# A change to a kernel

A Trainium2 kernel in raw Bass. Each change is traced through the code before it is run; then its result is given, and at the end why.

## The inputs

From the reference program:

~~~python
D_MODEL = 1024
BATCH = 1
SEQ = 256
DEPTH = 1
HEAD_DIM = 64
N_HEADS = 4
BRANCH_W = N_HEADS * HEAD_DIM
N_BRANCH = 4
Q_BLOCK = 128
CMP_BLOCK = 32
SEL_BLOCK = 64
SEL_TOPK = 16
NSA_WINDOW = 512
SWA_WINDOW = 128
SWA_KV_HEADS = 2
RET_CHUNK = 128
RMS_EPS = 1e-6
LN_EPS = 1e-5
NEG_INF = -1e30
TINY = 1e-30
FORCED_SCORE = 1e4
IN_WIDTHS = (
    BRANCH_W, 6 * HEAD_DIM, 3 * N_HEADS, BRANCH_W,
    BRANCH_W, SWA_KV_HEADS * HEAD_DIM, SWA_KV_HEADS * HEAD_DIM, BRANCH_W,
    BRANCH_W, BRANCH_W, BRANCH_W, BRANCH_W,
    BRANCH_W, BRANCH_W, BRANCH_W, BRANCH_W,
)
IN_W = sum(IN_WIDTHS)
IN_OFFSETS = tuple(int(v) for v in np.cumsum(IN_WIDTHS)[:-1])
DEPTH_2 = 2
N_A_LAYERS = DEPTH_2 // 2
N_B_LAYERS = DEPTH_2 - N_A_LAYERS
CONV_WIDTH = 31
DIFF_HEADS = 8
DIFF_HEAD_DIM = 64
DIFF_V_DIM = 2 * DIFF_HEAD_DIM
ROT_DIM = DIFF_HEAD_DIM // 4
ROPE_THETA = 500000.0
MEM_TOKENS = 256
MEM_HEADS = 4
MEM_HEAD_DIM = D_MODEL // MEM_HEADS
SUBLN_EPS = 1e-5
def setup_inputs(seed=0):
    out = dict(first_inputs(seed))
    for name, value in second_inputs(seed + 1).items():
        if name != "x":
            out[name + "_2"] = value
    return out
def setup_inputs(seed=0):
    import zlib
    import numpy as np
    out = dict(_drawn_inputs(seed))
    spreads = {}
    factors = {'b_ada': 3.063,
     'norm_g': 3.098,
     'cmp_pos': 8.0,
     'sink': 8.0,
     'norm_mix_2': 3.468,
     'norm_mem_2': 8.0,
     'norm_ffn_2': 3.117,
     'norm_final_2': 2.963,
     'conv_b_pw1_2': 5.93,
     'conv_ln_g_2': 2.907,
     'conv_ln_b_2': 5.5,
     'conv_b_pw2_2': 3.209,
     'kv_norm_2': 4.857,
     'diff_lambda_k1_2': 4.685,
     'diff_lambda_k2_2': 5.248,
     'diff_subln_g_2': 6.195}
    for name, (base, spread) in spreads.items():
        noise = np.random.default_rng([zlib.crc32(name.encode()), seed]).standard_normal(out[name].shape)
        drawn = base * np.exp(spread * noise) if base else spread * noise
        out[name] = jnp.asarray(drawn.astype(out[name].dtype))
    for name, factor in factors.items():
        out[name] = (out[name] * factor).astype(out[name].dtype)
    return out
~~~

## The kernel

This version passes the check below. Parts that the changes do not touch are left out, as marked.

~~~python
from contextlib import ExitStack
import numpy as np
import concourse.bass as bass
from concourse import mybir
F32 = mybir.dt.float32
F32R = mybir.dt.float32r
I32 = mybir.dt.int32
ALU = mybir.AluOpType
ACT = mybir.ActivationFunctionType
AX = mybir.AxisListType
P = 128
D = 1024
S = 256
NT = S // P
KT = D // P
HD = 64
NH = 4
BW = NH * HD
CMP = 32
NC = S // CMP
TAPS = 31
# ... lines 22 to 27 left out
CK, CN = 4, 512
# ... lines 29 to 56 left out
    first = np.zeros((P, FIRST_W), np.float32)
# ... lines 58 to 79 left out
    at = ("shift", "scale", "gate").index(name) * D + n * CN
    return [(pieces, nk, (name, n, f)) for f, (pieces, nk, _) in zip(range(0, KT, CK), chunks(ada, KT, [(at, CN)]))]
def weight_plan(w):
# ... lines 83 to 90 left out
    def even(m, tiles=KT):
# ... lines 92 to 95 left out
    gate = modulation(ada, "gate", 0) + modulation(ada, "gate", 1)
# ... lines 97 to 102 left out
    for i in ORDER:
        gates, branches = ([[(m, tiles, c)] for c in range(0, D, CN)] for m, tiles in ((w["w_merge"][0, i], KT), (w["w_br"][0, i], BW // P)))
# ... lines 105 to 129 left out
        even(d, tiles=FT)
# ... lines 131 to 152 left out
        self.k, self.name, self.eng = k, name, eng
        self.n, self.met, self.last, self.chunk, self.logs = 0, {}, None, 0, False
    def tells(self, sem, *events):
        self.n += 1
        self.last = At(self.name, self.n, sem, self.k.counted(sem, 1))
        self.mark(*events)
        return self.k.sem(sem), 1
# ... lines 160 to 164 left out
    def wait_ge(self, *events):
        if self.k.dry:
            return
        for e in events:
            at = self.k.told[e] if isinstance(e, (str, tuple)) else e
            if at is not None and self.met.get(at.line, 0) < at.n:
                self.eng.wait_ge(self.k.sem(at.sem), at.value)
                self.met[at.line] = at.n
class Ring:
    def __init__(self, name, tensors):
        self.name, self.tensors, self.at, self.keys = name, tensors, {}, []
    def take(self, key):
        if key not in self.at:
            self.at[key] = len(self.keys)
            self.keys.append(key)
        return self.of(key)
    def of(self, key):
        return self.tensors[self.at.get(key, 0) % len(self.tensors)]
    def free(self, key):
        return ("free", self.name, key)
    def before(self, key):
        i = self.at.get(key, 0) - len(self.tensors)
# ... lines 187 to 193 stand in the diff
        return ("taken", self.name, chunk)
    def free(self, chunk):
        return ("taken", self.before, chunk) if self.before else None
class Kernel:
    N_RAW, N_SPLIT = 4, 3
    def __init__(self, nc, ctx, w, out):
        self.nc, self.ctx, self.w, self.out = nc, ctx, w, out
        self.told, self.sems, self.dry = {}, {}, True
        self.plan = weight_plan(w)
        self.split = [i for i, (_, _, into) in enumerate(self.plan) if into is None]
        self.whole_weights = {into: i for i, (_, _, into) in enumerate(self.plan) if into}
        self.arena()
        self.at = self.base
        self.layout()
    def arena(self):
        size = 212224
        t = self.nc.alloc_sbuf_tensor("arena", [P, size // 4], F32)
        self.base = -(-(self.nc.sbuf_base - size) // 32) * 32
        self.top = self.base + size - 64
    def sb(self, name, shape, dt=F32, at=None):
        n = -(-4 * int(np.prod(shape[1:])) // 32) * 32
        if at is None:
            at, self.at = self.at, self.at + n
# ... lines 217 to 225 stand in the diff
        if name not in self.st:
            self.stat_at += n
            assert self.stat_at <= 728, self.stat_at
            self.st[name] = self.stats[:, self.stat_at - n:self.stat_at]
        return self.st[name]
    def tell(self, event, at):
        if self.dry:
            self.told[event] = at
# ... lines 234 to 249 left out
    def begin(self, dry):
# ... lines 251 to 253 left out
        self.pe, self.vec, self.act, self.pool, self.sp = (
            Lane(self, name, eng) for name, eng in zip(("pe", "vec", "act", "pool", "sp"), engines))
    def layout(self):
        w = self.w
        self.limit = self.top - 4 * FIRST_W
        self.common = self.sb("common", [P, COMMON_W])
        self.ident, self.ones, self.causal, self.invfreq, self.half = (
            self.common[:, at:at + n] for at, n in (COMMON[name] for name in ("ident", "ones", "causal", "invfreq", "half")))
        self.X, self.HN = self.sb("X", [P, NT, D]), self.sb("HN", [P, NT, D])
        self.gains_at = self.at
        self.gains = [self.sb(f"gain{i}", [P, D]) for i in range(2)]
        self.stats, self.stat_at, self.st = self.sb("stats", [P, 728]), 0, {}
        h = self.pair("H", KT)
        names = ["first", "merged", "conv", "ln", "mem0", "ffn0", "kv", "q", "att", "mem1", "ffn1"]
        ops = {name: Operand(name, h, before) for before, name in zip([None, *names], names)}
        self.H_first, self.H_merged, self.H_conv, self.H_ln, self.H_kv, self.H_q, self.H_att = (
            ops[name] for name in ("first", "merged", "conv", "ln", "kv", "q", "att"))
        self.H_mem, self.H_ffn = ([ops[f"{name}{layer}"] for layer in range(2)] for name in ("mem", "ffn"))
        self.w_raw = [self.sb(f"w_raw{i}", [P, CK * CN]) for i in range(self.N_RAW)]
        self.w_high = [self.sb(f"w_high{i}", [P, CK * CN], F32R) for i in range(self.N_SPLIT)]
        self.w_low = [self.sb(f"w_low{i}", [P, CK * CN], F32R) for i in range(self.N_SPLIT)]
        self.vector_rows, self.vector_cols = self.sb("vector_rows", [N_VECTOR_ROWS, P]), self.sb("vector_cols", [P, N_VECTOR_ROWS])
        at, self.vcol = 0, {}
        for name, (*_, n) in VECTORS.items():
            self.vcol[name] = self.vector_cols[:, at:at + n]
            at += n
        self.two_roots, self.neg_lam, self.c_silu = self.stat("two roots", 2 * NT), self.stat("neg lambda", 1), self.stat("c silu", KT)
# ... lines 281 to 284 left out
        self.product = Ring("product", [bank(f"product{i}") for i in range(4)])
        self.small = Ring("small", [bank(f"small{i}") for i in range(4)])
        common_end = self.at
        self.layout_condition()
        self.at = self.after_gate
        self.layout_branches()
        self.limit = self.top - 8 * KT * S
        self.mem_op = Operand("mem", self.pair("mem", KT, at=self.limit))
        self.at = common_end
# ... lines 294 to 300 left out
        self.gate = self.sb("gate", [P, D])
        self.after_gate = self.at
        self.c_row, self.cond_rows, self.cond_cols = self.sb("c_row", [KT, P]), self.sb("cond_rows", [3 * KT, P]), self.sb("cond_cols", [P, 3 * KT])
        self.scaled_x, self.whole = self.sb("scaled_x", [P, NT, D]), self.sb("whole", [P, CK, S])
# ... lines 305 to 330 left out
        self.part, self.sink = self.v_c[:, 0, :], self.sb("sink_row", [P, NH])
    def layout_second(self):
# ... lines 333 to 337 left out
        self.conv_in, self.conv_out = self.sb("conv_in", [P, KT, TAPS - 1 + S]), self.sb("conv_out", [P, KT, S])
        self.taps, self.tap_rows = self.sb("taps", [P, KT, TAPS]), self.sb("tap_rows", [TAPS, D])
        self.glu, self.diagonals = self.ring("glu", 2, [P, 2, S]), self.ring("diagonal", 4, [P, 4, P])
        self.mean_of, self.diag_root = self.sb("mean_of", [P, P]), self.sb("diag_root", [P, NT, P])
        self.variance = self.sb("ln_variance", [P, S])
        self.at = after_kv
        self.vals, self.attended = self.sb("vals", [P, NT, D]), self.sb("attended", [P, NT, D])
        self.q_t, self.k_t = self.sb("q_t", [P, DH, S]), self.sb("k_t", [P, DH, S])
        self.diff_rings = self.ring("drows", 4, [P, 512]), self.ring("dturned", 2, [P, 512])
        self.at = after_kv
        self.memory_rings = self.ring("mrows", 3, [P, 512]), self.ring("mturned", 2, [P, 512])
        self.q_mem = self.sb("q_mem", [P, KT, S])
        o = self.pair("o_mem", KT)
        self.o_mem = [Operand(f"o_mem{layer}", o) for layer in range(2)]
        self.at = after_junk
# ... lines 353 to 358 stand in the diff
    tasks, active, fill = list(tasks), [], iter(fill)
    while tasks or active:
        if ahead:
            next(fill, None)
        for task in list(active):
            if next(task, "end") == "end":
                active.remove(task)
        if tasks and len(active) < limit:
# ... lines 367 to 371 left out
    drain(fill)
# ... lines 373 to 375 left out
    while more or any(tasks or active for tasks, _, active in queues):
        for tasks, limit, active in queues:
# ... lines 378 to 385 left out
def drain(gen):
    for _ in gen:
        pass
# ... lines 389 to 391 left out
def chunk_view(k, t, i):
    pieces, nk, _ = k.plan[i]
    n = sum(n for _, n in pieces)
    return t[:, 0:nk * n].rearrange("p (k n) -> p k n", k=nk)
def act_split(k, n):
    if n < len(k.split):
        i, j = k.split[n], n % k.N_SPLIT
        k.act.wait_ge(("weights", i), ("multiplied", n - k.N_SPLIT) if n >= k.N_SPLIT else None)
        k.act.eng.activation(chunk_view(k, k.w_high[j], i), chunk_view(k, k.w_raw[i % k.N_RAW], i), ACT.Copy).then_inc(
            *k.act.tells("weights_high", ("weights high", i)))
def vec_split(k, n):
    if n < len(k.split):
        i, j = k.split[n], n % k.N_SPLIT
        raw, high, low = (chunk_view(k, t, i) for t in (k.w_raw[i % k.N_RAW], k.w_high[j], k.w_low[j]))
        k.vec.wait_ge(("weights high", i), ("weights", i), ("multiplied", n - k.N_SPLIT) if n >= k.N_SPLIT else None)
        k.vec.eng.tensor_tensor(low, raw, high.bitcast(F32), ALU.subtract).then_inc(*k.vec.tells("weights_low", ("weights low", i)))
        if i + 1 < len(k.plan) and k.plan[i + 1][2] and k.plan[i + 1][2][0] == "gate":
            vec_modulation(k, *k.plan[i + 1][2])
def vec_modulation(k, name, n, first):
    V, i = k.vec, k.whole_weights[name, n, first]
    raw, total = chunk_view(k, k.w_raw[i % k.N_RAW], i), k.sums_of[name][:, n * CN:(n + 1) * CN]
    V.wait_ge("c silu", ("weights", i), "gate bias" if name == "gate" else None)
# ... lines 414 to 429 left out
def pe_block(k, key, x, tiles, items, order=None, inside={}, early={}):
    pe = k.pe
    for b in range(1 + max(i[0] for i in items)):
        k.product.take((key, b))
    if order is None:
        order = [(first, items) for first in range(0, tiles, CK)]
    else:
        order = [(first, [i for i in items if i[0] in mine]) for first, mine in order]
    started = set()
    for step, (first, part) in enumerate(order):
        i = pe.chunk
        pe.chunk += 1
        high, low = (chunk_view(k, t[i % k.N_SPLIT], k.split[i]) for t in (k.w_high, k.w_low))
        pe.wait_ge(("weights low", k.split[i]), x.ready(first // CK))
        n = 0
        for b, off, t, col, w in part:
            bank = k.product.of((key, b))
            if b not in started:
                pe.wait_ge(k.product.before((key, b)))
            for j, kt in enumerate(range(first, min(first + CK, tiles))):
                for xs, ws in ((x.low, high), (x.high, low), (x.high, high)):
                    if t is None:
                        a, r, wide = ws[:, j, col:col + P], xs[:, kt, :], S
                    else:
                        a, r, wide = xs[:, kt, t * P:(t + 1) * P], ws[:, j, col:col + w], w
                    mm = pe.eng.matmul(bank[:, off:off + wide], a, r, start=b not in started, stop=True, skip_group_check=True)
                    started.add(b)
                    n += 1
                    if (step, n) in early:
                        mm.then_inc(*pe.tells("products", early[step, n]))
                    if (step, n) in inside:
                        inside[step, n]()
        mm.then_inc(*pe.tells("products", ("products", key, step), ("products", key), ("multiplied", i), x.taken(first // CK)))
        yield step
# ... lines 464 to 469 stand in the diff
    return pe_block(k, key, x, KT, [(2 * n + t, 0, t, 0, CN) for n in range(2) for t in range(NT)],
                    [(first, (2 * n, 2 * n + 1)) for first in range(0, KT, CK) for n in range(2)], inside)
def pe_turn(k, key, src, cols, *ready):
    bank = k.small.take(key)
    k.pe.wait_ge(*ready, k.small.before(key))
    for i, c in enumerate(cols):
        tr = k.pe.eng.transpose(bank[:, i * P:(i + 1) * P], src[:, c:c + P], k.ident)
    tr.then_inc(*k.pe.tells("turned", ("turned", key)))
def turned_views(k, key, x, tile0, t, n=CK):
    at = slice(tile0, tile0 + n)
    hi, lo = (v[:, at, t * P:(t + 1) * P] for v in (x.high, x.low))
    return hi, lo, k.small.of(key)[:, 0:P * n].rearrange("p (k n) -> p k n", n=P)
def act_turn(k, key, x, tile0, t, n=CK, scale=1.0):
    hi, _, ps = turned_views(k, key, x, tile0, t, n)
    k.act.wait_ge(x.free(tile0 // CK), ("turned", key))
    k.act.eng.activation(hi, ps, ACT.Copy, scale=scale).then_inc(*k.act.tells("operand_high", ("operand high", key)))
def vec_turn(k, key, x, tile0, t, n=CK, scale=None):
    hi, lo, ps = turned_views(k, key, x, tile0, t, n)
    k.vec.wait_ge(x.free(tile0 // CK), ("turned", key), ("operand high", key))
    if scale is None:
        low = k.vec.eng.tensor_tensor(lo, ps, hi.bitcast(F32), ALU.subtract)
    else:
        low = k.vec.eng.scalar_tensor_tensor(lo, ps, scale, hi.bitcast(F32), ALU.mult, ALU.subtract)
    low.then_inc(*k.vec.tells("operand_low", x.ready(tile0 // CK), k.small.free(key)))
def pool_row(k, sem, dst, vector, *events):
    k.pool.eng.dma_start(dst, vector.rearrange("(a n) -> a n", a=1).broadcast_to((P, vector.shape[0]))).then_inc(*k.landed(sem, *events))
def pool_inverse_root(k, key, sums, width, eps, ready, scale=1.0):
    g, n = k.pool, sums.shape[1]
    mean, root = k.stat(("mean", key), n), k.stat(("root", key), n)
    g.wait_ge(g.last, ready)
# ... lines 500 to 505 left out
class Norm:
    def __init__(self, k, name, x=None, of=None):
        self.k, self.name, self.x, self.of = k, name, x, of or name
    def views(self, n, t):
        at = slice(n * CN, (n + 1) * CN)
# ... lines 511 to 531 left out
        k, key = self.k, (self.name, n, b)
        bank = k.small.take(key)
# ... lines 534 to 545 left out
    def act_turn(self, n):
        A = self.k.act
        for b in range(2):
            key = (self.name, n, b)
            A.wait_ge(self.x.free(n), ("turned", key))
            for hi, _, ps, gain in self.turned(n, b):
                A.eng.activation(hi, ps, ACT.Copy, scale=gain).then_inc(*A.tells("operand_high", ("operand high", key)))
# ... lines 553 to 555 left out
    def vec_turn(self, n):
        V = self.k.vec
        for b in range(2):
            key = (self.name, n, b)
            V.wait_ge(self.x.free(n), ("turned", key), ("operand high", key))
            for hi, lo, ps, gain in self.turned(n, b):
                V.eng.scalar_tensor_tensor(lo, ps, gain, hi.bitcast(F32), ALU.mult, ALU.subtract).then_inc(
                    *V.tells("operand_low", self.x.ready(n), self.k.small.free(key)))
WIDE_PLACES, NARROW_PLACES = (9, 13), (16, 24)
def pe_add_to_x(k, key, x, norm, inside={}):
    for _ in pe_square(k, key, x, {**inside, **norm.pe_behind(3, 0, WIDE_PLACES)}):
        yield
def act_add_to_x(k, norm):
    for step in range(4):
# ... lines 570 to 575 left out
    for step in range(4):
# ... lines 577 to 585 left out
def vec_add(k, bank, done, norm, n, t, scale=None, *ready):
    V, x, ps = k.vec, k.X[:, t, n * CN:(n + 1) * CN], k.product.of(bank)[:, :]
    V.wait_ge(done, *ready)
    if scale is None:
        add = V.eng.tensor_tensor(x, x, ps, ALU.add)
    else:
        add = V.eng.scalar_tensor_tensor(x, ps, scale, x, ALU.mult, ALU.add)
    add.then_inc(*V.tells("x_sums", ("x", norm.name, n, t), k.product.free(bank)))
ROWS = {"norm_g": 0, "shift": KT, "scale": 2 * KT}
def pool_condition(k):
# ... lines 596 to 598 left out
    g.eng.memset(k.gate[:, :], 0.0).then_inc(*g.tells("pool_steps"))
    g.wait_ge(g.last)
    g.eng.dma_start(k.gate[0:1, :], w["b_ada"][0:1, 2 * D:3 * D]).then_inc(*k.landed("load_gate_bias", "gate bias"))
    pool_inverse_root(k, "first", k.stat(("sums", "first"), NT), D, RMS_EPS, "first squares")
    at = 0
# ... lines 604 to 609 left out
def pe_columns_of(k, name, n):
    key, at = ("columns", n), CK * ("scale", "shift").index(name)
    bank = k.product.take(key)
    k.pe.wait_ge((name, n), "common", None if at else k.product.before(key))
    for j in range(CK):
        c = (CK * n + j) * P
        mm = k.pe.eng.matmul(bank[:, at + j:at + j + 1], k.sums_of[name][:, c:c + P], k.ones[:, 0:1], start=at + j == 0, stop=True, skip_group_check=True)
    mm.then_inc(*k.pe.tells("columns", key))
def pe_turn_x(k, n):
    for b in range(2):
        bank = k.small.take(("x", n, b))
        k.pe.wait_ge("scaled x", k.small.before(("x", n, b)))
# ... lines 622 to 638 left out
def act_first_half(k, n):
    A, columns = k.act, k.stat(("columns", n), 2 * CK)
    for b in range(2):
        for j in range(2):
            f = 2 * b + j
            A.wait_ge(("x turned", n, b), ("columns copied", n), ("whole free", n))
            A.eng.activation(k.whole[:, f, :], k.small.of(("x", n, b))[:, S * j:S * (j + 1)], ACT.Identity, scale=columns[:, f:f + 1],
                             bias=columns[:, CK + f:CK + f + 1]).then_inc(*A.tells("whole", k.small.free(("x", n, b))))
        at = slice(CK * n + 2 * b, CK * n + 2 * b + 2)
        A.wait_ge(A.last)
        A.eng.activation(k.H_first.high[:, at, :], k.whole[:, 2 * b:2 * b + 2, :], ACT.Copy).then_inc(*A.tells("operand_high", ("first high", n, b)))
def act_condition(k):
# ... lines 651 to 654 left out
    for t in range(NT):
        A.wait_ge("x loaded")
        A.eng.activation(k.scaled_x[:, t, :], k.X[:, t, :], ACT.Square, accum_out=sums[:, t:t + 1]).then_inc(*A.tells("squares", "first squares"))
    for t in range(NT):
        A.wait_ge(A.last, ("root", "first"))
        A.eng.activation(k.scaled_x[:, t, :], k.X[:, t, :], ACT.Copy, scale=k.stat(("root", "first"), NT)[:, t:t + 1]).then_inc(*A.tells("scaled_x", "scaled x"))
# ... lines 661 to 667 left out
    V, columns, ps = k.vec, k.stat(("columns", n), 2 * CK), k.product.of(("columns", n))
    at = slice(CK * n, CK * (n + 1))
# ... lines 670 to 675 left out
def vec_first_low(k, n):
    V = k.vec
    for b in range(2):
        at = slice(CK * n + 2 * b, CK * n + 2 * b + 2)
        V.wait_ge(("first high", n, b))
        V.eng.tensor_tensor(k.H_first.low[:, at, :], k.whole[:, 2 * b:2 * b + 2, :], k.H_first.high[:, at, :].bitcast(F32), ALU.subtract).then_inc(
            *V.tells("operand_low", k.H_first.ready(n), ("whole free", n + 1)))
def vec_condition(k):
    V = k.vec
    V.mark(("whole free", 0))
    for name in ("scale", "shift"):
        for first in range(0, KT, CK):
# ... lines 688 to 695 left out
    for first in range(0, KT, CK):
# ... lines 697 to 703 left out
    at, n = FIRST[name]
# ... lines 705 to 707 left out
    at, end = FIRST[names[0]][0], sum(FIRST[names[-1]])
    k.pool.eng.dma_start(k.tables[:, at:end], k.w["first_constants"][:, at:end]).then_inc(*k.landed("load_" + names[0], *names))
def act_heads(k, key, b, dst, event, *ready):
    A, bank = k.act, k.product.of((key, b))[:, :].rearrange("p (j n) -> p j n", n=S)
    A.wait_ge(("products", key, 1), *ready)
# ... lines 713 to 717 left out
    for step in range(2):
# ... lines 719 to 723 left out
def act_vz(k, key, vt, zt, *ready):
    A, w_v, w_z, branch = k.act, vt.shape[-1], zt.shape[-1], key[0]
    for step in range(2):
        act_chunk(k)
        if step:
            for t in range(NT):
                bank = k.product.of((key, t))
                A.wait_ge(("products", key, 1), *ready)
# ... lines 732 to 736 left out
    V, w_z, branch = k.vec, zt.shape[-1], key[0]
    for step in range(2):
# ... lines 739 to 747 left out
    for _ in range(n):
# ... lines 749 to 751 left out
    bank = k.small.take(key)
# ... lines 753 to 756 left out
def pe_mix_keys(k, key, slot, v, h, done, values, *events):
    bank, vh, mm = k.small.take(key), slice(h * HD, (h + 1) * HD), k.pe.eng.matmul
# ... lines 759 to 769 left out
    V = k.vec
# ... lines 771 to 773 left out
    key, y = ("y", branch), k.y_ring.of(branch)
    bank = k.small.take(key)
# ... lines 776 to 779 left out
def turned_y_views(k, branch):
    x = k.y_op[branch]
    hi, lo = (v.rearrange("p k (t n) -> p t k n", t=NT) for v in (x.high, x.low))
    return x, hi, lo, k.small.of(("y", branch))[:, :].rearrange("p (t k n) -> p t k n", t=NT, n=P)
def act_turn_y(k, branch):
    x, hi, _, ps = turned_y_views(k, branch)
    k.act.wait_ge(x.free(0), ("turned", ("y", branch)))
    k.act.eng.activation(hi, ps, ACT.Copy).then_inc(*k.act.tells("operand_high", ("operand high", ("y", branch))))
def vec_turn_y(k, branch):
    x, hi, lo, ps = turned_y_views(k, branch)
# ... lines 790 to 794 left out
def act_merge_gate(k, i, n):
    A, key = k.act, ("gate", i, n)
    slot = k.sig.take(key)
    A.wait_ge(k.sig.before(key))
    for step in range(2):
# ... lines 800 to 812 left out
def vec_merge_branch(k, i, n):
    V, key, gate = k.vec, ("branch", i, n), ("gate", i, n)
    vec_chunk(k)
    slot = k.sig.of(gate)
    for t in range(NT):
        at, g, bank = k.merged[:, t, n * CN:(n + 1) * CN], slot[:, t, :], k.product.of((key, t))[:, :]
# ... lines 819 to 834 left out
    at, n = FIRST[name]
# ... lines 836 to 838 left out
    at, end = FIRST[names[0]][0], sum(FIRST[names[-1]])
# ... lines 840 to 861 left out
    for slot, vector in enumerate((w["final_g"], w["norm_mix_2"][0])):
# ... lines 863 to 870 left out
def vec_retention(k, h):
    V, key, decay = k.vec, ("d", h), table(k, "decay", NH)
    bank, slot = k.small.of(key), k.rows.of(key)
# ... lines 874 to 879 left out
    V, y, g = k.vec, k.y_ring.of("d"), NT * NH
# ... lines 881 to 899 left out
    pe, key, n, (rows, turned) = k.pe, ("c", h), S + P, k.stick_rings
# ... lines 901 to 903 left out
    sp, sums, after = turned.of(key), k.small.take(("c sums", h)), table(k, "after")
# ... lines 905 to 913 left out
    A, key, n, (rows, turned) = k.act, ("c", h), S + P, k.stick_rings
    bank, zt, sp = k.small.of(key)[:, 0:n], rows.of(key)[:, 0:n], turned.of(key)[:, 0:n]
    A.wait_ge(A.last, ("scores", key), rows.before(key))
    A.eng.activation(zt, bank, ACT.Copy, scale=HD ** -0.5).then_inc(*A.tells("sticks_act"))
    A.wait_ge(turned.before(key))
    A.eng.activation(sp, bank, ACT.Abs, scale=HD ** -0.5).then_inc(*A.tells("sticks_act", k.small.free(key)))
# ... lines 920 to 923 left out
    A.eng.activation(sp, sp, ACT.Exp, scale=-1.0).then_inc(*A.tells("sticks_act"))
    A.wait_ge(A.last)
    A.eng.activation(sp, sp, ACT.Ln, bias=1.0).then_inc(*A.tells("sticks_act", ("softplus", h)))
# ... lines 927 to 934 left out
    V, strict, key, n, (rows, turned) = k.vec, table(k, "strict"), ("c", h), S + P, k.stick_rings
# ... lines 936 to 944 left out
    bank = k.small.of(("c sums", h))
# ... lines 946 to 953 left out
def pe_softmax(k, name, q, kk_of, v_of, heads, t, queries, values):
    key, nk, pe = (name, heads[0], t), P * (t + 1), k.pe
    scores = k.small.take((key, "scores"))
    pe.wait_ge(queries, k.small.before((key, "scores")))
    for i, h in enumerate(heads):
        mm = pe.eng.matmul(scores[:, i * nk:(i + 1) * nk], q[:, h, t * P:(t + 1) * P], kk_of(h)[:, 0:nk],
# ... lines 960 to 966 left out
    for i, h in enumerate(heads):
        for j in range(t + 1):
            b = i * (t + 1) + j
            mm = pe.eng.matmul(mixed[:, i * HD:(i + 1) * HD], p[:, b * P:(b + 1) * P], v_of(h, j),
# ... lines 971 to 973 left out
    bank, rows = k.small.take((key, "turned")), k.rows.of(key)
# ... lines 975 to 978 left out
def act_turn_rows(k, key, n):
    A, slot = k.act, k.turned.take(key)
# ... lines 981 to 984 left out
    A, key, nh, nk = k.act, (name, heads[0], t), len(heads), P * (t + 1)
# ... lines 986 to 997 left out
def vec_softmax(k, name, heads, t, bias, y, room=None, gate=None, sink=False, add=False):
    V, key, nh, nk, h0 = k.vec, (name, heads[0], t), len(heads), P * (t + 1), heads[0]
# ... lines 1000 to 1033 left out
    part = k.part[:, 0:nh * HD].rearrange("p (h d) -> p h d", d=HD)
# ... lines 1035 to 1037 left out
def pe_compressed(k):
    pe = k.pe
    bank = k.small.take("pos")
# ... lines 1041 to 1046 left out
    bank = k.small.take("cmp")
    pe.wait_ge("cmp blocks", "cmp_w1", k.small.before("cmp"))
    for t in range(CMP // 2):
        mm = pe.eng.matmul(bank[:, 0:2 * NC], k.cmp_w1[:, t, :], k.cmp_t[:, :, :, t].rearrange("p j c -> p (j c)"), start=t == 0, stop=t == CMP // 2 - 1)
# ... lines 1051 to 1057 left out
    bank = k.small.take("cmp scores")
    pe.wait_ge("cmp keys copied", k.small.before("cmp scores"))
    for t in range(NT):
        for h in range(NH):
            c = (t * NH + h) * NC
            mm = pe.eng.matmul(bank[:, c:c + NC], k.q_a[:, h, t * P:(t + 1) * P], kc[0:HD, :], start=c == 0, stop=True, skip_group_check=True)
    mm.then_inc(*pe.tells("scores", "cmp scores"))
    yield
    bank, s, half = k.small.take("cmp turned"), k.rows.of("cmp"), NH * NC
# ... lines 1067 to 1071 left out
    bank, p = k.small.take("cmp mixed"), k.turned.of("cmp")
    pe.wait_ge("cmp turned copied", "cmp values copied", k.small.before("cmp mixed"))
    for t in range(NT):
        mm = pe.eng.matmul(bank[:, t * BW:(t + 1) * BW], p[0:half, t * P:(t + 1) * P], k.k_c[0:half, 0, :], start=t == 0, stop=True, skip_group_check=True)
# ... lines 1076 to 1095 left out
    V, half = k.vec, NH * NC
# ... lines 1097 to 1101 left out
        rows, at = k.cmp_t[:, j, :, :], slice(j * CMP // 2, (j + 1) * CMP // 2)
# ... lines 1103 to 1163 left out
def branch_queues(lane, told, d, c, b, a, finish, mem):
    base = lane.chunk
    def after(name, n):
        yield from wait_for(told, name, n)
        yield
        norm, gate, turn = finish[name]
# ... lines 1170 to 1185 left out
        self.chunk = 0
# ... lines 1187 to 1192 left out
        for _ in range(N_FILL):
# ... lines 1194 to 1200 left out
        for _ in range(4):
            yield
    def group(name, heads, t):
        key = (name, heads[0], t)
# ... lines 1205 to 1209 left out
        for _ in range(3):
# ... lines 1211 to 1253 left out
        for step in range(2):
# ... lines 1255 to 1266 left out
        bank = k.product.of(("a_qk", 1))
# ... lines 1268 to 1297 left out
def vec_branches(k):
    V, told = k.vec, dict.fromkeys("abcd", 0)
# ... lines 1300 to 1323 left out
    ready = {"d": ("d z",), "c": ("c z", "y_c"), "b": ("b z",), "a": ("a z",)}
    finish = {name: (vec_retention_norm(k) if name == "d" else (), lambda name=name: vec_gate_y(k, name, k.y_ring.of(name), k.z[name], *ready[name]),
                     lambda name=name: vec_turn_y(k, name)) for name in "dcba"}
    interleave(V, branch_queues(V, told, [vec_retention(k, h) for h in range(NH)], [vec_stick(k, h) for h in range(NH)], b,
                                a_order(sel, vec_compressed(k, y_a), win), finish, mem()), fill())
def vec_a_vz(k):
    V = k.vec
    for step in range(2):
# ... lines 1332 to 1343 left out
        at = slice(i * NT, (i + 1) * NT)
# ... lines 1345 to 1356 left out
def pe_first_output(k):
# ... lines 1358 to 1363 left out
    drain(pe_square(k, "w_out", k.H_merged))
    k.pe.ended("first")
def act_first_output(k):
# ... lines 1367 to 1374 left out
    for _ in range(4):
        act_chunk(k)
    for part, n in ((0, 0), (0, 1), (1, 0), (1, 1)):
        if (part, n) == (0, 1):
            next(k.fills["act"])
        for t in range(NT):
            i = part * 2 * NT + n * NT + t
            A.wait_ge(A.last, ("first x", part, n, t))
            A.eng.activation(junk, k.X[:, t, n * CN:(n + 1) * CN], ACT.Square, accum_out=squares[:, i:i + 1]).then_inc(
# ... lines 1384 to 1386 left out
def vec_first_output(k):
    V = k.vec
    k.fills["vec"] = vec_chunks(k, 8)
    for n in range(D // CN):
        drain(vec_merge_branch(k, ORDER[-1], n))
# ... lines 1392 to 1398 left out
    def normed(n):
        for _, t, at in blocks[NT * n:NT * n + NT]:
            V.wait_ge(V.last, ("first gain", 1))
            V.eng.tensor_tensor(k.HN[:, t, at], k.X[:, t, at], k.gains[1][:, at], ALU.mult).then_inc(*V.tells("gained"))
    for _ in range(3):
        vec_chunk(k)
    for n, t, at in blocks:
        bank, x, hn = ("w_out", 2 * n + t), k.X[:, t, at], k.HN[:, t, at]
        V.wait_ge(("products", "w_out", n + 2), "layer gate")
        V.eng.tensor_tensor(hn, k.product.of(bank)[:, :], k.gate[:, at], ALU.mult).then_inc(*V.tells("vec_steps", k.product.free(bank)))
# ... lines 1409 to 1412 left out
    for n, t, at in blocks:
# ... lines 1414 to 1431 left out
    V.eng.tensor_tensor(roots[:, NT:2 * NT], roots[:, 0:NT], roots[:, NT:2 * NT], ALU.mult).then_inc(*V.tells("two_roots", "two roots"))
    V.ended("first")
    V.wait_ge(*k.all_ended("first"))
def pe_memory_keys(k, layer, inside=({}, {})):
# ... lines 1436 to 1439 left out
def act_keys_out(k, layer, n):
    A, key = k.act, ("keys", layer, n)
    for b in range(2):
        A.wait_ge(A.last, ("products", key, 1))
        A.eng.activation(k.mem_keys[:, 4 * n + 2 * b:4 * n + 2 * b + 2, :], k.product.of((key, b))[:, :].rearrange("p (k n) -> p k n", n=S),
                         ACT.Copy).then_inc(*A.tells("memory_kv", ("mem keys", layer), k.product.free((key, b))))
def act_values_out(k, layer, n):
    A, key = k.act, ("values", layer, n)
    A.wait_ge(("products", key, 1))
# ... lines 1449 to 1451 left out
def act_memory_keys(k, layer, inside={}):
# ... lines 1453 to 1461 left out
def pe_memory(k, layer):
    pe, norm = k.pe, k.norms["mem", layer]
    drain(pe_block(k, ("mem q", layer, 0), k.H_mem[layer], KT, FEATURES, inside=norm.pe_behind(0, 1, NARROW_PLACES)))
# ... lines 1465 to 1468 left out
    drain(second)
# ... lines 1470 to 1475 left out
    drain(pe_add_to_x(k, ("mem out", layer), k.o_mem[layer], k.norms["ffn", layer], {
# ... lines 1477 to 1479 left out
def pe_memory_scores(k, layer, h):
    key, pe = ("mem", layer, h), k.pe
    bank = k.small.take((key, "scores"))
    pe.wait_ge(("mem q", layer, h), ("mem keys", layer), k.small.before((key, "scores")))
    for t in range(NT):
        for j in range(MHT):
            kt = h * MHT + j
            mm = pe.eng.matmul(bank[:, t * S:(t + 1) * S], k.q_mem[:, kt, t * P:(t + 1) * P], k.mem_keys[:, kt, :],
                               start=t == 0 and j == 0, stop=True, skip_group_check=True)
    mm.then_inc(*pe.tells("scores", ("scores", key)))
def pe_memory_turn(k, layer, h):
    key, pe = ("mem", layer, h), k.pe
    bank, s = k.small.take((key, "turned")), k.rows.of(key)[:, :].rearrange("p (t n) -> p t n", t=NT)
# ... lines 1493 to 1496 left out
def pe_memory_mix(k, layer, h):
# ... lines 1498 to 1500 left out
    for f in range(MHT):
        c = (h * MHT + f) * P
        for j in range(2):
            mm = pe.eng.matmul(bank[:, f * S:(f + 1) * S], k.mem_values[:, j, c:c + P], p[:, j * S:(j + 1) * S],
                               start=f == 0 and j == 0, stop=True, skip_group_check=True)
    mm.then_inc(*pe.tells("mixed", ("mixed", key), k.turned.free(key)))
def act_memory_q(k, layer, h):
    A, key, (n, b) = k.act, ("mem q", layer, h // 2), (h // 2, h % 2)
    A.wait_ge(("products", key, 1))
# ... lines 1510 to 1520 left out
def act_memory(k, layer):
# ... lines 1522 to 1549 left out
    drain(out)
# ... lines 1551 to 1555 left out
def act_attended(k, layer, h):
    hi, _, ps = attended_views(k, layer, h)
    k.act.wait_ge(("mixed", ("mem", layer, h)))
    k.act.eng.activation(hi, ps, ACT.Copy).then_inc(*k.act.tells("operand_high", ("attended high", layer, h)))
def vec_attended(k, layer, h):
    hi, lo, ps = attended_views(k, layer, h)
    k.vec.wait_ge(("mixed", ("mem", layer, h)), ("attended high", layer, h))
    k.vec.eng.tensor_tensor(lo, ps, hi.bitcast(F32), ALU.subtract).then_inc(
        *k.vec.tells("operand_low", k.o_mem[layer].ready(h // 2), k.small.free((("mem", layer, h), "mixed"))))
def vec_memory_tops(k, layer, h):
# ... lines 1566 to 1570 left out
    V.eng.tensor_reduce(top, ps, AX.X, ALU.max).then_inc(*V.tells("vec_steps"))
# ... lines 1572 to 1580 left out
def vec_memory(k, layer):
# ... lines 1582 to 1608 left out
    drain(out)
# ... lines 1610 to 1616 left out
def pe_feed(k, layer):
    pe, norm, H, hidden = k.pe, k.norms["ffn", layer], k.H_ffn[layer], k.hidden[layer]
    wide2 = FEATURES + [(b + 2, *item) for b, *item in FEATURES]
    for step in pe_block(k, ("both", layer), H, KT, wide2, [(first, banks) for first in range(0, KT, CK) for banks in ((0, 1), (2, 3))],
                         norm.pe_behind(0, 1, NARROW_PLACES)):
        if step == 1:
            key = ("ffn roots", layer)
            bank = k.small.take(key)
            pe.wait_ge(("ffn diagonal", layer), k.small.before(key))
# ... lines 1626 to 1633 stand in the diff
        early = {((FT - 1) // CK, 3 * ((FT - 1) % CK + 1)): ("first tokens", layer)} if n == 1 and not after.x else {}
        for step in pe_columns(k, ("down", layer, n), hidden, FT, early=early):
            if n == 1 and step == 0 and after.x:
                for b in range(2):
                    after.pe_turn(0, b)
        if n == 0:
            pe.ended(("down", layer))
    pe.mark(("ffn end", layer))
def mid_view(slot, b):
    return slot[:, 2 * b:2 * b + 2, :]
def act_feed(k, layer, beside=None):
    A, norm, beside = k.act, k.norms["ffn", layer], iter(beside or ())
    def gates(n, banks):
        slot = k.mids.of((layer, n))
        for b in range(len(banks)):
            at = mid_view(slot, b)
            A.wait_ge(("scaled", layer, n, b))
            A.eng.activation(at, at, ACT.Silu).then_inc(*A.tells("gated", ("gated", layer, n, b)))
    def ups(n, nb):
        slot = k.mids.of((layer, n))
        for b in range(nb):
            f = CK * n + 2 * b
            A.wait_ge(("hidden", layer, f))
            A.eng.activation(k.hidden[layer].high[:, f:f + 2, :], mid_view(slot, b), ACT.Copy).then_inc(
# ... lines 1658 to 1693 left out
    A.wait_ge(*k.all_ended(("down", layer)), ("ffn end", layer))
def vec_feed(k, layer, beside=None):
    V, norm, beside = k.vec, k.norms["ffn", layer], iter(beside or ())
    two_roots = k.ffn_roots[:, :].unsqueeze(1).broadcast_to((P, 2, S))
    def gates(n, done, banks):
        slot = k.mids.take((layer, n))
        for b, bank in enumerate(banks):
            at, ps = mid_view(slot, b), k.product.of(bank)[:, :].rearrange("p (k n) -> p k n", n=S)
            V.wait_ge(V.last, done, k.mids.before((layer, n)))
            V.eng.tensor_tensor(at, ps, two_roots, ALU.mult).then_inc(*V.tells("scaled", ("scaled", layer, n, b), k.product.free(bank)))
    def ups(n, done, banks):
        slot = k.mids.of((layer, n))
        for b, bank in enumerate(banks):
            f, hidden = CK * n + 2 * b, k.hidden[layer]
            at, ps = mid_view(slot, b), k.product.of(bank)[:, :].rearrange("p (k n) -> p k n", n=S)
            hi, lo = hidden.high[:, f:f + 2, :], hidden.low[:, f:f + 2, :]
            V.wait_ge(done, ("gated", layer, n, b))
# ... lines 1711 to 1716 stand in the diff
        if step == 0:
            norm.vec_turn(1)
        if step == 1:
            for t in range(NT):
                V.wait_ge(("root", norm.name))
                V.eng.tensor_scalar(k.ffn_diagonal[:, t, :], k.ident, norm.root(t), None, ALU.mult).then_inc(
                    *V.tells("ffn_diagonal", ("ffn diagonal", layer)))
            V.wait_ge(("ffn roots", layer))
            V.eng.tensor_copy(k.ffn_roots[:, :], k.small.of(("ffn roots", layer))[:, 0:S]).then_inc(*V.tells("ffn_roots", k.small.free(("ffn roots", layer))))
        if step == 2:
            gates(0, ("products", key, 2), [(key, 0), (key, 1)])
        if step == 3:
# ... lines 1729 to 1739 stand in the diff
    key = ("ffn last", layer)
    gates(FULL, ("products", key), [(key, 0)])
    ups(FULL, ("products", key), [(key, 1)])
    after = k.norms["after", layer]
    for n in range(D // CN):
        for step in range(-(-FT // CK)):
            vec_chunk(k)
            if n == 1 and step == 0 and after.x:
                after.vec_turn(0)
        for t in range(NT):
            if after.x:
                vec_add(k, (("down", layer, n), t), ("products", ("down", layer, n)), after, n, t, norm.root(t), ("root", norm.name))
            else:
                vec_last_add(k, (("down", layer, n), t), ("first tokens", layer) if n == 1 and t == 0 else ("products", ("down", layer, n)), after, n, t, norm)
        if n == 0:
            V.ended(("down", layer))
    V.wait_ge(*k.all_ended(("down", layer)), ("ffn end", layer))
def pool_feed(k, layer):
# ... lines 1758 to 1771 left out
    k.pool.wait_ge(*k.all_ended(("down", layer)), ("ffn end", layer))
# ... lines 1773 to 1792 left out
def pe_conv(k):
# ... lines 1794 to 1796 left out
    def tap_products():
        yield
        for n, (f, group) in enumerate(TAP_GROUPS):
# ... lines 1800 to 1802 left out
            slot = k.diagonals.of(n)
            pe.wait_ge(("diagonal", n))
            for i, tap in enumerate(group):
                mm = pe.eng.matmul(bank[:, 0:S], slot[:, i, :], k.conv_in[:, f, tap:tap + S], start=tap == 0, stop=tap == TAPS - 1)
            mm.then_inc(*pe.tells("taps", ("taps", f), k.diagonals.free(n)))
# ... lines 1808 to 1810 left out
    for n in range(KT // 2):
        drain(pe_block(k, ("glu", n), k.H_conv, KT, GLU))
# ... lines 1813 to 1823 left out
    drain(pe_taps)
# ... lines 1825 to 1828 left out
    for f in order:
        pe.wait_ge(("conv out", f))
        mm = pe.eng.matmul(bank[:, 0:S], k.mean_of[:, :], k.conv_out[:, f, :], start=f == order[0], stop=f == order[-1])
    mm.then_inc(*pe.tells("ln_sums", "ln means"))
# ... lines 1833 to 1835 left out
    for f in range(KT):
        pe.wait_ge(("ln squared", f // CK))
        mm = pe.eng.matmul(bank[:, 0:S], k.mean_of[:, :], k.HN[:, :, :].rearrange("p t (k n) -> p (t k) n", n=S)[:, f, :], start=f == 0, stop=f == KT - 1)
    mm.then_inc(*pe.tells("ln_sums", "ln squares"))
    bank = k.small.take("ln variances")
    pe.wait_ge("ln variance", k.small.before("ln variances"))
    for t in range(NT):
        mm = pe.eng.matmul(bank[:, t:t + 1], k.variance[:, t * P:(t + 1) * P], k.ident[:, 0:1], start=t == 0, stop=True, skip_group_check=True)
    mm.then_inc(*pe.tells("ln_sums", "ln variances turned"))
# ... lines 1845 to 1848 left out
    drain(fill)
    pe.ended("conv")
    drain(pe_add_to_x(k, "pw2", k.H_ln, k.norms["mem", 0]))
# ... lines 1852 to 1855 left out
def act_conv(k):
    A = k.act
    for t in range(NT):
        A.wait_ge("two roots")
        A.eng.activation(k.HN[:, t, 0:CN], k.HN[:, t, 0:CN], ACT.Copy, scale=k.two_roots[:, NT + t:NT + t + 1]).then_inc(
# ... lines 1861 to 1863 left out
    def diagonal(n):
        if n < len(TAP_GROUPS):
            f, group = TAP_GROUPS[n]
            slot = k.diagonals.take(n)
            A.wait_ge(k.diagonals.before(n))
            for i, tap in enumerate(group):
                A.eng.activation(slot[:, i, :], k.ident, ACT.Copy, scale=k.taps[:, f, tap:tap + 1]).then_inc(*A.tells("diagonals", ("diagonal", n)))
# ... lines 1871 to 1879 left out
    for n in range(KT // 2):
        act_chunk(k)
        act_chunk(k)
        slot, key = k.glu.take(n), ("glu", n)
        for i in range(2):
            f = 2 * n + i
            A.wait_ge(A.last, ("products", key), k.glu.before(n))
            A.eng.activation(slot[:, i, :], k.product.of((key, 1))[:, i * S:(i + 1) * S], ACT.Sigmoid, bias=k.vcol["b_pw1"][:, KT + f:KT + f + 1]).then_inc(
# ... lines 1888 to 1894 left out
    drain(pe_taps)
# ... lines 1896 to 1904 left out
    for h in range(2):
        A.wait_ge(("ln scaled", h))
# ... lines 1907 to 1909 left out
    drain(fill)
    A.ended("conv")
    drain(act_add_to_x(k, k.norms["mem", 0]))
    A.wait_ge(*k.all_ended("conv"))
def vec_conv(k):
    V, pad = k.vec, TAPS - 1
    u, y = k.conv_in, k.conv_out
    for t in range(NT):
        V.wait_ge("two roots")
        V.eng.tensor_scalar(k.HN[:, t, CN:D], k.HN[:, t, CN:D], k.two_roots[:, NT + t:NT + t + 1], None, ALU.mult).then_inc(
# ... lines 1920 to 1931 left out
    def residual(t):
        V.wait_ge("conv b2", "two roots")
        V.eng.scalar_tensor_tensor(k.X[:, t, :], k.X[:, t, :], k.two_roots[:, t:t + 1], k.gains[1][:, :], ALU.mult, ALU.add).then_inc(*V.tells("residuals"))
# ... lines 1935 to 1956 left out
    for n in range(KT // 2):
        key = ("glu", n)
        for step in range(2):
            vec_chunk(k)
            if step:
                slot, bank = k.glu.of(n), k.product.of((key, 0))
                for i in range(2):
                    f = 2 * n + i
                    V.wait_ge(("products", key), ("glu gates", n))
# ... lines 1966 to 1979 left out
    drain(pe_taps)
    drain(vec_taps)
# ... lines 1982 to 1984 left out
    for h in range(2):
        at = slice(h * CK, (h + 1) * CK)
        V.wait_ge("ln means")
        V.eng.tensor_tensor(y[:, at, :], y[:, at, :], means, ALU.subtract).then_inc(*V.tells("ln_centred", ("ln centred", h), k.small.free("ln means")))
# ... lines 1989 to 2085 left out
def act_to_heads(k, name, n, t, bank, done, *ready):
    A, dst = k.act, k.attended[:, t, n * CN:(n + 1) * CN]
# ... lines 2088 to 2113 left out
def pe_differential(k):
# ... lines 2115 to 2145 left out
    def group(heads, t):
        nh, nk, key = len(heads), P * (t + 1), ("diff", heads[0], t)
        for c in range(2):
# ... lines 2149 to 2151 left out
            for i, h in enumerate(heads):
                mm = pe.eng.matmul(bank[:, i * nk:(i + 1) * nk], k.q_t[r, h, t * P:(t + 1) * P], k.k_t[r, h, 0:nk],
# ... lines 2154 to 2165 left out
        for i, h in enumerate(heads):
            for j in range(t + 1):
                b = i * (t + 1) + j
                mm = pe.eng.matmul(bank[:, i * P:(i + 1) * P], p[:, b * P:(b + 1) * P], k.vals[:, j, h * P:(h + 1) * P],
# ... lines 2170 to 2470 left out
~~~

## The check

Each version is built for the chip and then run in the instruction-level simulator with its race detector on. The run must end, and the outputs must be finite and agree with the reference within bounds. A version can fail by a data race, a semaphore race, a deadlock, NaN or inf, wrong values, a read of memory that it has not written, or a refusal by the build. The simulator fills memory that was never written with NaN and refuses most reads of bytes that still belong to an earlier tile.

## Change 1, to the kernel above

~~~diff
--- before.py
+++ after.py
@@ -187,7 +187,7 @@
         return self.free(self.keys[i]) if i >= 0 else None
 class Operand:
     def __init__(self, name, parts, before=None):
-        self.name, (self.high, self.low), self.before = name, parts, before
+        self.name, (self.high, self.low, self.parts), self.before = name, parts, before
     def ready(self, chunk):
         return ("ready", self.name, chunk)
     def taken(self, chunk):
@@ -217,9 +217,15 @@
             assert self.at <= self.limit, (name, self.at)
         return self.nc.alloc_sbuf_tensor_at(name, list(shape), dt, offset=at)
     def pair(self, name, tiles, n=S, at=None):
-        step = 4 * tiles * n
-        return tuple(self.sb(f"{name}_{part}", [P, tiles, n], F32R, None if at is None else at + i * step)[:, :, :]
-                     for i, part in enumerate(("high", "low")))
+        step, own = 4 * tiles * n, at is None
+        at = self.at if own else at
+        if own:
+            self.at += 2 * step
+            assert self.at <= self.limit, (name, self.at)
+        shapes = [P, tiles, n], [P, tiles, n], [P, 2, tiles, n]
+        high, low, whole = (self.sb(f"{name}_{part}", shape, F32R, where) for part, shape, where in zip(
+            ("high", "low", "parts"), shapes, (at, at + step, at)))
+        return high[:, :, :], low[:, :, :], whole[:, :, :, :]
     def ring(self, name, n, shape):
         return Ring(name, [self.sb(f"{name}{i}", shape) for i in range(n)])
     def stat(self, name, n):
@@ -353,6 +359,7 @@
         hidden = self.pair("hidden", FT)
         self.hidden = [Operand(f"hidden{layer}", hidden) for layer in range(2)]
         self.mids = self.ring("mid", 2, [P, CK, S])
+        self.up_sums = [self.sb(f"up_sums{b}", [P, 2, S]) for b in range(2)]
         self.ffn_diagonal, self.ffn_roots = self.sb("ffn_diagonal", [P, NT, P]), self.sb("ffn_roots", [P, S])
         self.positions, self.lambda_rows = self.sb("positions", [P, NT], I32), self.sb("lambda_rows", [P, 4, HD])
 def weave(tasks, fill=(), limit=3, ahead=False):
@@ -464,6 +471,25 @@
 def tokens(w=CN):
     return [(t, 0, t, 0, w) for t in range(NT)]
 FEATURES = [(i // 2, S * (i % 2), None, P * i, P) for i in range(CK)]
+def pe_apart(k, key, ring, x):
+    pe = k.pe
+    for b in range(CK):
+        ring.take((key, b))
+    for step, first in enumerate(range(0, KT, CK)):
+        i = pe.chunk
+        pe.chunk += 1
+        high, low = (chunk_view(k, t[i % k.N_SPLIT], k.split[i]) for t in (k.w_high, k.w_low))
+        pe.wait_ge(("weights low", k.split[i]), x.ready(step))
+        for b in range(CK):
+            bank, column = ring.of((key, b)), slice(b * P, (b + 1) * P)
+            if step == 0:
+                pe.wait_ge(ring.before((key, b)))
+            for j in range(CK):
+                pe.eng.matmul(bank[:, :].rearrange("p (i n) -> p i n", n=S), high[:, j, column], x.parts[:, :, first + j, :], start=first + j == 0,
+                              stop=True, skip_group_check=True)
+                mm = pe.eng.matmul(bank[:, 0:S], low[:, j, column], x.high[:, first + j, :], start=False, stop=True, skip_group_check=True)
+        mm.then_inc(*pe.tells("products", ("products", key), ("multiplied", i), x.taken(step)))
+        yield step
 def pe_columns(k, key, x, tiles, inside={}, early={}):
     return pe_block(k, key, x, tiles, tokens(), None, inside, early)
 def pe_square(k, key, x, inside={}):
@@ -1626,8 +1652,8 @@
             pe.eng.matmul(bank[:, 0:S], k.ones, k.ffn_diagonal[:, :, :].rearrange("p t n -> p (t n)"), start=True, stop=True).then_inc(
                 *pe.tells("spread", key))
     for n in range(1, FULL):
-        drain(pe_block(k, ("ffn gate", layer, n), H, KT, FEATURES))
-        drain(pe_block(k, ("ffn up", layer, n), H, KT, FEATURES))
+        drain(pe_apart(k, ("ffn gate", layer, n), k.product, H))
+        drain(pe_apart(k, ("ffn up", layer, n), k.small, H))
     drain(pe_block(k, ("ffn last", layer), H, KT, FEATURES))
     after = k.norms["after", layer]
     for n in range(D // CN):
@@ -1711,6 +1737,30 @@
             V.eng.tensor_tensor(at, at, ps, ALU.mult).then_inc(*V.tells("hidden", ("hidden", layer, f), k.product.free(bank)))
             V.wait_ge(("hidden", layer, f), ("hidden high", layer, f))
             V.eng.tensor_tensor(lo, at, hi.bitcast(F32), ALU.subtract).then_inc(*V.tells("operand_low", hidden.ready(f // CK), k.mids.free((layer, n))))
+    def add_parts(ring, key, f, dst, *ready):
+        bank = ring.of((key, f))
+        V.wait_ge(("products", key), *ready)
+        V.eng.tensor_reduce(dst, bank[:, :].rearrange("p (i n) -> p n i", n=S), AX.X, ALU.add).then_inc(*V.tells("parts_added", ring.free((key, f))))
+    def gates_apart(n, key):
+        slot = k.mids.take((layer, n))
+        for b in range(2):
+            at = mid_view(slot, b)
+            for i in range(2):
+                add_parts(k.product, key, 2 * b + i, at[:, i, :], k.mids.before((layer, n)))
+            V.wait_ge(V.last)
+            V.eng.tensor_tensor(at, at, two_roots, ALU.mult).then_inc(*V.tells("scaled", ("scaled", layer, n, b)))
+    def ups_apart(n, key):
+        slot = k.mids.of((layer, n))
+        for b in range(2):
+            for i in range(2):
+                add_parts(k.small, key, 2 * b + i, k.up_sums[b][:, i, :])
+        for b in range(2):
+            f, hidden, at = CK * n + 2 * b, k.hidden[layer], mid_view(slot, b)
+            hi, lo = hidden.high[:, f:f + 2, :], hidden.low[:, f:f + 2, :]
+            V.wait_ge(V.last, ("gated", layer, n, b))
+            V.eng.tensor_tensor(at, at, k.up_sums[b][:, :, :], ALU.mult).then_inc(*V.tells("hidden", ("hidden", layer, f)))
+            V.wait_ge(("hidden", layer, f), ("hidden high", layer, f))
+            V.eng.tensor_tensor(lo, at, hi.bitcast(F32), ALU.subtract).then_inc(*V.tells("operand_low", hidden.ready(f // CK), k.mids.free((layer, n))))
     for step in range(4):
         vec_chunk(k)
         key = ("both", layer)
@@ -1729,11 +1779,10 @@
             ups(0, ("products", key, 3), [(key, 2), (key, 3)])
     next(beside, None)
     for n in range(1, FULL):
-        for part, name in ((gates, "ffn gate"), (ups, "ffn up")):
+        for part, name in ((gates_apart, "ffn gate"), (ups_apart, "ffn up")):
             vec_chunk(k)
             vec_chunk(k)
-            key = (name, layer, n)
-            part(n, ("products", key), [(key, 0), (key, 1)])
+            part(n, (name, layer, n))
         next(beside, None)
     vec_chunk(k)
     vec_chunk(k)
~~~

### Trace

1. The hunks in order.
- `Operand.__init__` unpacks three views: high, low, parts.
- `pair` allocates high at `at`, low at `at + step`, and a third tensor `parts` of shape [P, 2, tiles, n] over both. It now advances `self.at` itself.
- `layout_...` adds `up_sums0/1`, each [P, 2, 256] fp32, 2 KiB each, 4 KiB per partition.
- `pe_apart` is new: four output features, one bank per feature, moving operand `x.parts[:, :, kt, :]` (2 x 256 columns), plus a 256-column matmul of low weights into the first half.
- `pe_feed` uses `pe_apart` on `k.product` for gates and on `k.small` for ups, n from 1 to FULL-1.
- `vec_feed` gains `add_parts`, `gates_apart`, `ups_apart`; the loop calls them.

2. Arithmetic of the new product. The old block sums low·high, high·low, high·high for each kt. The new one gives half 0 = W_high·x_high + W_low·x_high, half 1 = W_high·x_low. The sum of halves is the same three terms. Part index 0 of `parts` lies at `at`, which is `high`; index 1 at `at + step` with step = 4·tiles·n bytes, which is `low`. Row size 2·tiles·n·4 matches. Values agree.

3. Accumulation flags. `start=first + j == 0` is on the first matmul in each bank: 512 columns, the entire bank, all written. The next writes columns 0:256 with `start=False` and accumulates where the bits were set. Later kt accumulate on both halves. Python precedence makes `first + j == 0` the comparison `(first + j) == 0`. Each bank holds one group only. The order j within b keeps the start first. The Trainium skill's PSUM page says the first matmul of a group clears the bits of the bank and later ones add; that fits.

4. Shape legality. Output `bank[:, :]` is rearranged "p (i n) -> p i n" with n=256, so bank must be 512 wide; `product` banks are used as `[:, :]` with n=S for two halves in `vec_feed`, and `small` banks as `[:, :]` in `turned_y_views` with t=2, k=2, n=128, so 512. Moving operand is [P, 2, 256], strides tiles·256 and 1: 512 elements, within the moving maximum of 128x512. Partition dim is dim 0 stepping one row. Step 8·256 = 2048 elements fits 16 bits. Stationary `high[:, j, column]` is [P, 128]. dtype F32R for both. Legal.

5. Does anything else unpack `pair` into two? `Operand(...)` gets `h`, `self.pair("mem", KT, at=self.limit)`, `o`, `hidden`: all through Operand. Other `pair` users may sit in omitted lines 305 to 330 (`y_op`), where nothing shown indicates another form. `mem_op` with `at=self.limit`: own is False, `self.at` untouched, as before. Operands over `pair("H")` have identical addresses: the old `sb` rounded each n to 32 bytes, and 4·8·256 = 8192 is a multiple of 32. `hidden` with FT tiles also is a multiple of 1024.

6. Alias between `H_parts` and `H_high`, `H_low`. Are the reads of `parts` ordered after writers? `pe.wait_ge(..., x.ready(step))` awaits the vector's low write, which itself waited ("operand high", key). ACT's high write precedes it through that semaphore. `ready` events were already met by PE in the "both" block. `x.high` and `x.parts` are distinct tensors on one region, as `alloc_sbuf_tensor_at` aliases are used throughout, so the address is what counts. The reader releases by `x.taken(step)` on the last matmul of the chunk; PE completes in program order, so it covers all.

7. `taken` overwritten repeatedly: `tell` sets `told[event] = at` in the dry run, so the last emission wins: the "ffn last" block. Same for ("products", key): `pe_apart` tells it twice, last step wins, so `add_parts` waits for step 1. Good. `("multiplied", i)` uses the chunk counter, 2 per block as before: KT/CK = 2 chunks, and each `pe_block` over FEATURES used 2. VEC's `vec_chunk` twice per part is unchanged.

8. Ring counts. `product` has 4, `small` 4. Old gate took 2 product banks; the new takes 4, in sequence. `before(key)` gives the free event of the key four takes earlier. For n=1: the prior product keys are ("both",0..3), four takes; gate bank b waits for both b. Those are freed in `gates(0)` and `ups(0)` through `k.product.free(bank)`. For n=2: gates wait for gate 1 keys, freed by `add_parts`. "ffn last" takes 2, waiting on gate FULL-1 keys 0 and 1; the `down` blocks take 2 each for n=0 and 1. All are freed before in vector program order.
The event of `ring.free((key, f))` = ("free", ring name, (key, f)); `before` calls `self.free(self.keys[i])` with the same tuple. Match.

9. `small` takes: before n=1 come the ffn norm turns and ("ffn roots", layer). Are the four earlier `small` keys freed? `before` on ups n=1 b=0..3 resolves to the last four small takes: among them "ffn roots" (freed by the `tensor_copy` line) and norm turns of this norm, freed in `vec_turn` via `k.small.free(key)`. `norm.pe_behind(0, 1, NARROW_PLACES)` turns part 1 during the first step; vector frees it at step 0. All precede gates 1 in the vector stream.
After the feed, `after.pe_turn(0, b)` takes small banks whose previous user is up FULL-1, freed by `ups_apart`. For layer 0, `beside` generators run beside the feed.

10. Does `beside` use the `small` or `product` ring on PE between blocks? `pe_feed` has no `beside`, only `act_feed`, `vec_feed`. So PE takes are in program order. The beside items in vector or ACT may be conversions of independent data, with lines omitted; no PSUM ring is taken by them on PE.

11. Deadlock test over `small`. PE: gate1 needs both banks freed; up1 needs small freed; gate2 needs gate1 parts added; up2 needs up1 parts added. Vector order: add gate1, scale, add up1 (all four, before the wait on "gated"), then multiply. The wait on `("gated", layer, n, b)` depends on ACT's Silu, which waits only "scaled". `("hidden high")` needs ACT `ups`, waiting ("hidden", layer, f). ACT `act_chunk` splits wait on ("multiplied", n-3). Per block of 2 chunks PE advances after vec's lows; vec does two chunks before each part, so weights for the part exist. Chunk lead is unchanged. No cycle.

12. Same-engine hazards in vector. `add_parts` writes `at[:, i, :]`, then `V.wait_ge(V.last)` awaits the newest "parts_added" increment. Does the latest value cover both i? The counts are on one semaphore incremented by one engine in sequence; the value awaited is the total, so both have fired. The multiply in place follows. In `ups_apart`, `V.last` at b=0 is the fourth add, covering all `up_sums`. At b=1 `V.last` is the low subtract of b=0; `met` by line then holds a later n, and the wait is on semaphore "operand_low". The wait at b=0 already covered the adds.

13. WAR on `up_sums`: next n's adds write up_sums while the previous multiply read it. Previous multiply told ("hidden", layer, f), and vector itself waits `("hidden", layer, f)` before the low subtract. Ordered. Mid slot: `mids.before((layer,n))` is the free of (layer, n-2), told by the b=1 low subtract; ACT's reads precede through "hidden high". `at` read by the multiply after "gated": ACT completed. Ordered.

14. ACT side key names: ACT `gates(n, banks)` and `ups(n, nb)` wait ("scaled", layer, n, b), ("hidden", layer, f), both still told with b in 0..1, f = 4n+2b. Its `slot = k.mids.of(...)` matches. ACT does not read PSUM product there in the printed lines.

15. The reduce: `tensor_reduce(dst, [P, 256, 2], AX.X, ADD)`, reducing the innermost 2, fp32 PSUM in, fp32 SBUF out. One tensor input from PSUM, non-unit stride 256 elements. The existing `tensor_reduce(top, ps, AX.X, ALU.max)` has the same argument order. dst is F32, so no low-precision refusal. `dst` [P, 256] matches the output count.

16. "parts_added" is a new semaphore, only vector increments it. The core has 256 semaphores, of which some are reserved; the number in use is in omitted lines. `tells` creates it by `k.sem`.

17. Space: +4096 bytes in the third layout at `after_junk`, with limit governed by `self.limit`, which is `self.top` minus the memory operand; FT and totals sit in omitted lines, so the total cannot be formed. The order of the assert would refuse the build if over. `pair` asserts the same limit.

18. Bank conflicts: add_parts reads a bank while PE writes another; the bank is reused only after `before`. ups read `small` while PE writes product gate n+1: different banks. Within `pe_apart`, a step-0 wait precedes the first write for each b.

19. Overall. The riskiest access is the second-step use of `small` by the ups, closed by `pe.wait_ge(ring.before((key, b)))` with the frees in `add_parts`; next the fp32 parts view, closed by `at, at + step, at`. Residual risk is the unseen space total and semaphore count. The forecast is a pass.

Verdict before the run: it passes the check (chance of passing: 77 in 100).

### Result

The version read memory that it had not written, or went out of bounds.

~~~text
RuntimeError: Attempt to read data for sbuf tensor H_parts_57 (id: 15) accessed memory that's potentially conflicting with
  - H_high_55 (line 218, 
~~~

## Trying a fix

The message refuses a read through H_parts (57, id 15) because its bytes conflict with H_high (55); its line 218 is the `alloc_sbuf_tensor_at` return in `sb`, and the rest is cut. The change makes `pair` allocate three tensors over one region. ACT writes `x.high`, the vector engine writes `x.low`, and nothing writes `parts`, so the bytes still belong to H_high and H_low when `pe_apart` reads `x.parts[:, :, first + j, :]`. The semaphores order the accesses, but shared addresses do not transfer ownership, contrary to step 6. A repair must write and read through one tensor. `pair` is the place, since every printed writer takes its views from there, and it mends `hidden`, `o_mem` and `mem` too: one `parts` tensor, with high and low as its slices 0 and 1.

~~~diff
--- before.py
+++ after.py
@@ -218,13 +218,6 @@
         return self.nc.alloc_sbuf_tensor_at(name, list(shape), dt, offset=at)
     def pair(self, name, tiles, n=S, at=None):
-        step, own = 4 * tiles * n, at is None
-        at = self.at if own else at
-        if own:
-            self.at += 2 * step
-            assert self.at <= self.limit, (name, self.at)
-        shapes = [P, tiles, n], [P, tiles, n], [P, 2, tiles, n]
-        high, low, whole = (self.sb(f"{name}_{part}", shape, F32R, where) for part, shape, where in zip(
-            ("high", "low", "parts"), shapes, (at, at + step, at)))
-        return high[:, :, :], low[:, :, :], whole[:, :, :, :]
+        whole = self.sb(f"{name}_parts", [P, 2, tiles, n], F32R, at)
+        return whole[:, 0, :, :], whole[:, 1, :, :], whole[:, :, :, :]
     def ring(self, name, n, shape):
         return Ring(name, [self.sb(f"{name}{i}", shape) for i in range(n)])
~~~

Writes of either half and the combined read now name one tensor, so no second owner remains. Addresses and total space stay the same: the tensor takes 8·tiles·256 bytes, a multiple of 32. The integer index drops a dimension, as `self.v_c[:, 0, :]` already does. The remaining risks are a left-out use of the old layout, the 4096-byte shift of the buffers after `up_sums`, and a fault in the new products or sums that the early stop hid. A pass is likely. Chance of passing: 80 in 100.

The patched version passed the check.

The run confirms that slices of one tensor satisfy the check and that no second fault shows; it was not run on a chip. Addresses, waits and arithmetic are unchanged, so the patch only quiets the check. Nothing of the change is given up. "it mends `hidden`, `o_mem` and `mem` too" is too much: `pe_apart` is called with `H` alone, and no printed line reads `parts` of those.

## Why change 1 failed

The rule is in the check's text: the simulator "refuses most reads of bytes that still belong to an earlier tile". Before the change `pe_block` read `x.high` and `x.low`, the same tensors that were written, so the rule was kept. By the code, a chip would read the same bytes in the same order in the failing version, so only the checker objects; the chip was not run.

The trace in hindsight. Step 6 went wrong. It saw that parts, high and low are distinct tensors on one region, then closed with "so the address is what counts". That assumed that the simulator tracks addresses only, although the check's printed text speaks of the tile that bytes belong to.

Its support, that `alloc_sbuf_tensor_at` aliases are used throughout, does not carry over. The printed overlays (`self.at = after_kv`, `self.at = common_end`) reuse space for different contents, whereas `parts` is meant to read data written under another name.

Step 19 repeated the error, closing the parts view by `at, at + step, at`, and called it fp32 though it is `F32R`. Step 2's arithmetic holds: it shows that the values would match, not that the read is allowed. The trace named no second fault, and the patched version showed none.

To carry over. When a change allocates a further tensor over bytes that other names write, and then reads through it, check who owns those bytes in the simulator, not just the address and the semaphore. Views sliced from a single allocation passed here where a separately allocated overlay was refused.
